# A change to a kernel

A Trainium2 kernel in raw Bass. Each change is traced through the code before it is run; then its result is given, and at the end why.

## The inputs

From the reference program:

~~~python
D_MODEL = 2048
BATCH = 1
SEQ = 256
DEPTH = 1
CHUNK = 64
D_MIX = D_MODEL
D_LRU = D_MIX // 2
D_CONV = D_MIX - D_LRU
LRU_HEADS = 16
LRU_HEAD_DIM = D_LRU // LRU_HEADS
LRU_C = 8.0
LRU_CONV_W = 4
CONF_GROUPS = 16
CONF_CONV_W = 31
N_GROUPS = 4
EXPERTS_PER_GROUP = 8
TOP_K = 2
D_EXPERT = D_MODEL // 4
LN_EPS = 1e-5
DN_ALPHA = (2 * DEPTH) ** 0.25
DN_BETA = (8 * DEPTH) ** -0.25
kernel_name = "hymba_rglru_conformer_hiermoe_deepnorm"
_drawn_inputs = setup_inputs
def setup_inputs(seed: int = 0) -> dict:
    key = jax.random.key(seed)
    ks = jax.random.split(key, 32)
    f32 = jnp.float32
    L = DEPTH
    G, E, F = N_GROUPS, EXPERTS_PER_GROUP, D_EXPERT
    def nrm(k, shape, scale):
        return jax.random.normal(k, shape, f32) * scale
    u = jax.random.uniform(ks[10], (L, D_LRU), f32, 0.9, 0.999)
    s = u ** (1.0 / LRU_C)
    return {
        "x": nrm(ks[0], (BATCH, SEQ, D_MODEL), 1.0),
        "ln_in_g": 1.0 + nrm(ks[1], (D_MODEL,), 0.02),
        "ln_in_b": nrm(ks[2], (D_MODEL,), 0.02),
        "w_in": nrm(ks[3], (L, D_MODEL, 2 * D_LRU + 2 * D_CONV), D_MODEL ** -0.5),
        "lru_conv_w": nrm(ks[4], (L, LRU_CONV_W, D_LRU), LRU_CONV_W ** -0.5),
        "lru_conv_b": nrm(ks[5], (L, D_LRU), 0.02),
        "lru_w_a": nrm(ks[6], (L, LRU_HEADS, LRU_HEAD_DIM, LRU_HEAD_DIM), LRU_HEAD_DIM ** -0.5),
        "lru_b_a": nrm(ks[7], (L, D_LRU), 0.02),
        "lru_w_x": nrm(ks[8], (L, LRU_HEADS, LRU_HEAD_DIM, LRU_HEAD_DIM), LRU_HEAD_DIM ** -0.5),
        "lru_b_x": nrm(ks[9], (L, D_LRU), 0.02),
        "lru_lambda": jnp.log(s) - jnp.log1p(-s),
        "conf_conv_w": nrm(ks[11], (L, CONF_CONV_W, D_CONV), CONF_CONV_W ** -0.5),
        "conf_conv_b": nrm(ks[12], (L, D_CONV), 0.02),
        "conf_ln_g": 1.0 + nrm(ks[13], (L, D_CONV), 0.02),
        "conf_ln_b": nrm(ks[14], (L, D_CONV), 0.02),
        "w_out": nrm(ks[15], (L, D_MIX, D_MODEL), D_MIX ** -0.5 * DN_BETA),
        "ln1_g": 1.0 + nrm(ks[16], (L, D_MODEL), 0.02),
        "ln1_b": nrm(ks[17], (L, D_MODEL), 0.02),
        "router_group_w": nrm(ks[18], (L, D_MODEL, G), D_MODEL ** -0.5),
        "router_group_b": nrm(ks[19], (L, G), 0.01),
        "router_expert_w": nrm(ks[20], (L, D_MODEL, G * E), D_MODEL ** -0.5),
        "router_expert_b": nrm(ks[21], (L, G * E), 0.01),
        "exp_w_gate": nrm(ks[22], (L, G, E, D_MODEL, F), D_MODEL ** -0.5),
        "exp_w_up": nrm(ks[23], (L, G, E, D_MODEL, F), D_MODEL ** -0.5),
        "exp_w_down": nrm(ks[24], (L, G, E, F, D_MODEL), F ** -0.5 * DN_BETA),
        "ln2_g": 1.0 + nrm(ks[25], (L, D_MODEL), 0.02),
        "ln2_b": nrm(ks[26], (L, D_MODEL), 0.02),
    }
def setup_inputs(seed=0):
    import zlib
    import numpy as np
    out = dict(_drawn_inputs(seed))
    spreads = {}
    factors = {'lru_b_a': 64.0,
     'lru_b_x': 64.0,
     'conf_conv_b': 4.98,
     'conf_ln_g': 7.349,
     'conf_ln_b': 20.042,
     'router_group_b': 21.624,
     'router_expert_b': 24.625,
     'ln2_g': 20.393,
     'ln2_b': 21.606,
     'lru_conv_b': 3.896}
    for name, (base, spread) in spreads.items():
        noise = np.random.default_rng([zlib.crc32(name.encode()), seed]).standard_normal(out[name].shape)
        drawn = base * np.exp(spread * noise) if base else spread * noise
        out[name] = __import__('jax').numpy.asarray(drawn.astype(out[name].dtype))
    for name, factor in factors.items():
        out[name] = (out[name] * factor).astype(out[name].dtype)
    return out
~~~

## The kernel

This version passes the check below. Parts that the changes do not touch are left out, as marked.

~~~python
from contextlib import ExitStack
import concourse.bass as bass
from concourse import mybir
D = 2048
SEQ = 256
P = 128
TT = SEQ // P
KD = D // P
HALF = D // 2
CT = HALF // P
LRU_TAPS = 4
CONF_TAPS = 31
HEAD = 64
GROUPS = 4
PER_GROUP = 8
EXPERTS = GROUPS * PER_GROUP
F = D // 4
SLOTS = 64
BLOCKS = SEQ // SLOTS
ITEMS = (2 * SEQ - 1) // (SLOTS + 1)
# ... lines 21 to 23 left out
RING = 8
# ... lines 25 to 28 left out
CHUNK = SLOT // KD
PAIRS = HALF // CHUNK
OUT_CHUNKS = D // CHUNK
GU_PIECES = 4
DOWN_PIECES = 2
KP = KD // GU_PIECES
PAIR = 2 * (GU_PIECES + DOWN_PIECES)
UNROLL = 2
BODY = UNROLL * PAIR
TURNS = BODY // RING
NPAIRS = EXPERTS // 2
# ... lines 40 to 46 stand in the diff
R_LCW = 0
R_LCB = R_LCW + LRU_TAPS * CT
R_BA, R_BX, R_LAM = R_LCB + CT, R_LCB + 2 * CT, R_LCB + 3 * CT
R_CCB, R_CLG, R_CLB = R_LCB + 4 * CT, R_LCB + 5 * CT, R_LCB + 6 * CT
# ... lines 51 to 59 stand in the diff
    f32r = mybir.dt.float32r
# ... lines 61 to 65 left out
    with ctx:
        def sb(name, shape, dt=f32):
            return ctx.enter_context(nc.sbuf_tensor(name, shape, dt))
        def sem(name):
            return ctx.enter_context(nc.semaphore(name))
# ... lines 71 to 84 left out
        ident = sb("ident", [P, P])
        mean_w = sb("mean_w", [P, P])
        before = sb("before", [P, P])
        ones = sb("ones", [P, P])
        slot_id = sb("slot_id", [P, BLOCKS, SLOTS])
        router_w = sb("router_w", [P, KD, GROUPS + EXPERTS])
        router_b = sb("router_b", [P, GROUPS + EXPERTS])
        eps = sb("eps", [P, 1])
        stats = sb("stats", [P, TT, 8, 6])
        moments = sb("moments", [P, TT, 2])
        rstd = sb("rstd", [P, TT])
        rank = sb("rank", [P, TT, EXPERTS])
        weight = sb("weight", [P, TT, EXPERTS])
        mask = sb("mask", [P, TT, EXPERTS])[:, :, :]
# ... lines 99 to 105 stand in the diff
        rt = sb("rt", [P, 512])
        psum = ctx.enter_context(nc.psum_tensor("psum", [P, 8, 512], f32))
        h_t = turned[:, :].rearrange("p (k t) -> p k t", k=KD)
        mix_t = region[:, :].rearrange("p (k t) -> p k t", k=KD)
        total = region[:, :].rearrange("p (t d) -> p t d", t=TT)
        h_in_t = mix_t
        gain1 = region[:, 0:D]
        shift1 = region[:, D:2 * D]
        gain2 = ring[:, LAST_SLOT, 0:D]
        shift2 = ring[:, LAST_SLOT, D:2 * D]
        part_hi = act_hi[:, :].rearrange("p (k t) -> p k t", k=KD)
        part_lo = act_lo[:, :].rearrange("p (k t) -> p k t", k=KD)
# ... lines 118 to 152 left out
        place = turned[:, 2560:3072].rearrange("p (a t) -> p a t", a=2)
        sig = turned[:, 3072:3328]
        hid = turned[:, 3328:3840].rearrange("p (a f) -> p a f", a=2)
        y_sb = scaling[:, 0:2048].rearrange("p (n c) -> p n c", n=4)
        hid_t = scaling[:, 2048:2560].rearrange("p (a c s) -> p a c s", a=2, c=2)
# ... lines 158 to 160 left out
        gain_here = [sem(f"gain_here{i}") for i in range(3)]
        chunk_here = [sem(f"chunk_here{s}") for s in range(RAW)]
        arrived = [sem(f"arrived{s}") for s in range(RING)]
# ... lines 164 to 169 left out
        var_ready = sem("var_ready")
        root_ready = sem("root_ready")
# ... lines 172 to 175 left out
        logits_t = sem("logits_t")
        logits_copied = sem("logits_copied")
# ... lines 178 to 180 left out
        hi_act = sem("hi_act")
        hi_vec = sem("hi_vec")
        h_lo_ready = sem("h_lo_ready")
# ... lines 184 to 213 left out
        h2t_act = sem("h2t_act")
        h2t_vec = sem("h2t_vec")
        logits_ready = sem("logits_ready")
# ... lines 217 to 223 left out
        xg_copied = sem("xg_copied")
# ... lines 225 to 235 left out
        added = sem("added")
        total_ready = sem("total_ready")
        i_gu = sem("i_gu")
        i_silu = sem("i_silu")
        i_hid = sem("i_hid")
        i_hid_turned = sem("i_hid_turned")
        i_hid_copied = sem("i_hid_copied")
        i_down = sem("i_down")
        i_y = sem("i_y")
        i_scattered = sem("i_scattered")
# ... lines 246 to 251 stand in the diff
        out_v = out.rearrange("b (t p) d -> (b t) p d", p=P)
# ... lines 253 to 258 left out
        down_slot = [ring[:, s, :].rearrange("p (c d) -> p c d", c=2) for s in range(RING)]
        raw_slot = [w_raw[:, s, :].rearrange("p (k c) -> p k c", k=KD) for s in range(RAW)]
        in_cols = [QUARTER_OF[q] * HALF + CHUNK * i for q, i in IN_ORDER]
        def chunk_no(q, i):
# ... lines 263 to 268 stand in the diff
        def split_part(w, j):
            return w[:, j % 2, :].rearrange("p (k c) -> p k c", k=KD if j < 2 * len(IN_ORDER) else CT)
# ... lines 271 to 274 left out
        def _(sp):
            for t in range(TT):
                sp.dma_start(rows[:, t, :], x_v[t]).then_inc(x_here[t], 16)
# ... lines 278 to 304 left out
            def load_body(g):
                for j in range(BODY):
# ... lines 307 to 316 left out
                    first, q = 2 * (g * UNROLL + j // PAIR), j % PAIR
# ... lines 318 to 324 left out
            def load_item(i):
                expert = sp.value_load(items[0:1, 1, bass.ds(i, 1)], min_val=0, max_val=EXPERTS - 1)
                for q in range(ITEM_PIECES):
                    if isinstance(i, int):
                        await_piece((LOOPS - 1) * UNROLL, BODY - RING + q)
                    elif q == 0:
                        sp.wait_ge(i_down, i)
                    load(q, q % GU_PIECES, expert, q >= GU_PIECES)
            sp.wait_ge(items_ready, 1)
            n_items = sp.value_load(items[0:1, 0, 0:1], min_val=0, max_val=ITEMS)
            with sp.If(n_items > 0):
                load_item(0)
# ... lines 337 to 349 stand in the diff
            nc.gpsimd.memset(before[:, :], 1.0).then_inc(zeroed, 1)
# ... lines 351 to 358 left out
            pool.dma_start(gain0, io["ln_in_g"].partition_broadcast(P)).then_inc(gain_here[0], 16)
            pool.dma_start(shift0, io["ln_in_b"].partition_broadcast(P)).then_inc(gain_here[0], 16)
# ... lines 361 to 383 left out
            def lower_w(j):
# ... lines 385 to 395 stand in the diff
            pool.wait_ge(mix_lo, 2)
            pool.dma_start(gain1, io["ln1_g"][0].partition_broadcast(P)).then_inc(gain_here[1], 16)
            pool.dma_start(shift1, io["ln1_b"][0].partition_broadcast(P)).then_inc(gain_here[1], 16)
            pool.wait_ge(gain_here[1], 32)
            for t in range(TT):
# ... lines 401 to 404 left out
                nc.gpsimd.tensor_tensor(rows[:, t, :], rows[:, t, :], shift1, ALU.add).then_inc(h2_ready, 1)
            for t in range(TT):
                pool.wait_ge(h2_ready, 2 * TT)
# ... lines 408 to 413 stand in the diff
                src = io[name]
# ... lines 415 to 417 left out
                act.dma_start(dst[r:r + n, :], src).then_inc(done, 16)
# ... lines 419 to 439 left out
            nc.scalar.copy(norm_p[:, :], psum[:, 3, 0:ROWS_N]).then_inc(norm_p_ready, 1)
            act.wait_ge(norm_p_ready, 1)
            def even_banks(dst, turned_sem, done, g, b, split=False):
                for f in range(0, 4 * TT, 2):
# ... lines 444 to 448 left out
                                                   scale=norm_p[:, g + kk:g + kk + 1])
# ... lines 450 to 456 stand in the diff
            upper_w(1)
            act.wait_ge(params_turned, 1)
            nc.scalar.copy(chan, psum[:, 7, 0:ROWS_A + TAP_ROWS]).then_inc(chan_ready, 1)
# ... lines 460 to 462 left out
            def conf_gate(i):
                act.wait_ge(w_used, 2 * chunk_no("gate", i) + 2)
                if i >= 2:
                    act.wait_ge(glu_ready, i - 1)
                nc.scalar.activation(conf_sig[:, i % 2], chunk_bank("gate", i), ACT.Sigmoid).then_inc(conf_sig_ready, 1)
            def lru_take(i):
# ... lines 469 to 472 left out
            def lru_gelu(i):
# ... lines 474 to 477 left out
            def lru_decays(i):
                act.wait_ge(gates_ready, i + 1)
                if i >= 1:
                    act.wait_ge(state_ready, i)
                for c in range(2):
                    cc = 2 * i + c
                    nc.scalar.activation(r_gate[:, c], psum[:, 4, c * SEQ:(c + 1) * SEQ], ACT.Sigmoid,
                                         bias=chan[:, R_BA + cc:R_BA + cc + 1]).then_inc(sca, 1)
                    nc.scalar.activation(i_gate[:, c], psum[:, 5, c * SEQ:(c + 1) * SEQ], ACT.Sigmoid,
                                         bias=chan[:, R_BX + cc:R_BX + cc + 1]).then_inc(sca, 1)
                if i == 0:
                    act.wait_ge(rates_ready, 1)
                act.wait_ge(sca, 6 * i + 4)
                for c in range(2):
                    cc = 2 * i + c
                    nc.scalar.activation(a_dec[:, c], r_gate[:, c], ACT.Exp, scale=decay[:, 7, cc:cc + 1]).then_inc(sca, 1)
                    nc.scalar.activation(a_th[:, c], r_gate[:, c], ACT.Tanh, scale=decay[:, 6, cc:cc + 1])
                act.wait_ge(sca, 6 * i + 6)
                nc.scalar.activation(a_sq, a_dec, ACT.Square).then_inc(decays_ready, 1)
# ... lines 497 to 514 stand in the diff
            upper_w(first_out + 1)
            lru_decays(3)
            lru_root(3)
            act.wait_ge(cvar_ready, 1)
            nc.scalar.activation(conf_rstd, psum[:, 7, 0:SEQ], ACT.Sqrt, bias=eps[:, 0:1]).then_inc(conf_root, 1)
# ... lines 520 to 526 left out
            for t in range(TT):
# ... lines 528 to 536 stand in the diff
                act.wait_ge(xg_gathered, n * QUARTERS + q + 1)
                bank = gather_bank(n, q)
                nc.scalar.copy(xg[:, q * 4:(q + 1) * 4, :], psum[:, bank, :].rearrange(
                    "p (k s) -> p k s", k=4)).then_inc(xg_copied, 1)
            def take_place(n, parity):
                act.wait_ge(place_turned, n + 1)
                nc.scalar.copy(place[:, parity, :], psum[:, 2, 0:SEQ]).then_inc(place_copied, 1)
            def silu(n, e):
                act.wait_ge(gu_used, (n * 2 + e + 1) * GU_PIECES)
                nc.scalar.activation(sig, psum[:, 1, 0:F // 2], ACT.Silu).then_inc(silu_done, 1)
# ... lines 547 to 552 left out
            with act.Fori(0, LOOPS) as g:
                for u in range(UNROLL):
# ... lines 555 to 563 left out
                    for i in range(4):
                        act.wait_ge(y_done, n * 4 + i + 1)
# ... lines 566 to 584 stand in the diff
        @block.vector
        def _(dve):
# ... lines 587 to 591 left out
            def link(ins):
                dve.wait_ge(vec, step(ins))
# ... lines 594 to 600 left out
            def standardise(t, n, src):
                dve.wait_ge(root_ready, n)
                link(V.reciprocal(rstd[:, t:t + 1], rstd[:, t:t + 1]))
                return V.tensor_scalar(out=src[:, t, :], in0=src[:, t, :], scalar1=moments[:, t, 0:1],
                                       scalar2=rstd[:, t:t + 1], op0=ALU.subtract, op1=ALU.mult)
# ... lines 606 to 608 left out
            for t in range(TT):
                standardise(t, t + 1, rows).then_inc(norm_ready, 1)
            def odd_banks(dst, turned_sem, done, g, b, split=False):
                for f in range(1, 4 * TT, 2):
                    dve.wait_ge(turned_sem, f + 1)
                    for k in range(4):
                        kk = 4 * (f % 4) + k
                        ins = V.tensor_scalar(out=dst[:, kk, (f // 4) * P:(f // 4 + 1) * P], in0=psum[:, 4 + f % 4, k * P:(k + 1) * P],
                                              scalar1=norm_p[:, g + kk:g + kk + 1], scalar2=norm_p[:, b + kk:b + kk + 1],
                                              op0=ALU.mult, op1=ALU.add)
# ... lines 619 to 628 stand in the diff
                m = step(V.tensor_tensor(rows[:, t, :], rows[:, t, :], gain0, ALU.mult))
# ... lines 630 to 668 left out
                V.tensor_tensor(glu[:, i % 2, :, CONF_TAPS - 1:], conf_sig[:, i % 2], chunk_bank("value", i), ALU.mult).then_inc(glu_ready, 1)
                dve.wait_ge(glu_ready, i + 1)
                return taps([conv[:, 2 * i + c] for c in range(2)], glu[:, i % 2], R_CCW, R_CCB, CONF_TAPS, i)
            def lru_conv(i):
# ... lines 673 to 675 left out
                for c in range(2):
# ... lines 677 to 679 left out
                    ins = V.scalar_tensor_tensor(out=a_in[:, b, c], in0=lru_in[:, b, c, k:k + SEQ],
# ... lines 681 to 692 stand in the diff
                    ins = V.tensor_tensor_scan(out=state[:, c], data0=a_dec[:, c], data1=drive[:, c], initial=0.0,
                                               op0=ALU.mult, op1=ALU.add)
                ins.then_inc(state_ready, 1)
                dve.wait_ge(state_ready, i + 1)
                dve.wait_ge(gelu_ready, i + 1)
                V.tensor_tensor(mix_t[:, 2 * i:2 * i + 2, :], state, gelu[:, b], ALU.mult).then_inc(lru_done, 1)
            def split_mix(first, n):
                part = (slice(None), slice(first, first + n))
                V.tensor_copy(part_hi[part], mix_t[part]).then_inc(mix_hi, 1)
                dve.wait_ge(mix_hi, mix_parts[0] + 1)
                mix_parts[0] += 1
                V.tensor_tensor(part_lo[part], mix_t[part], part_hi[part], ALU.subtract).then_inc(mix_lo, 1)
            mix_parts = [0]
            conf_conv(0)
# ... lines 707 to 725 stand in the diff
            split_mix(0, CT)
# ... lines 727 to 734 left out
            for n in range(OUT_CHUNKS):
                cols = slice(n * CHUNK, (n + 1) * CHUNK)
# ... lines 737 to 780 left out
            def pick_first(dst, src, top, n):
# ... lines 782 to 786 left out
                link(V.tensor_reduce(out=first, in_=cand[:, :, 0:n], axis=AX.X, op=ALU.min))
                link(V.tensor_tensor(dst, cand[:, :, 0:n], wide(first, n), ALU.is_equal))
            dve.wait_ge(gates_here, 16 * 8)
            dve.wait_ge(logits_ready, 1)
            link(V.tensor_tensor(logits, psum[:, 2, 0:TT * (GROUPS + EXPERTS)].rearrange("p (a b) -> p a b", a=TT),
                                 router_b[:, :].unsqueeze(1).to_broadcast([P, TT, GROUPS + EXPERTS]), ALU.add))
            link(V.tensor_reduce(out=top_g, in_=logits[:, :, 0:GROUPS], axis=AX.X, op=ALU.max))
            link(V.tensor_tensor(exp_in[:, :, 0:GROUPS], logits[:, :, 0:GROUPS], wide(top_g, GROUPS), ALU.subtract))
            pick_first(group, logits[:, :, 0:GROUPS], top_g, GROUPS)
            link(V.tensor_scalar(out=group, in0=group, scalar1=-1.0, scalar2=big, op0=ALU.add, op1=ALU.mult))
# ... lines 797 to 840 left out
            def add_round(n, r, bank=3, stat=False):
                t, q = r // 4, r % 4
                dve.wait_ge(scattered, n * ROUNDS + r + 1)
                dst = total[:, t, q * 512:(q + 1) * 512]
                V.tensor_tensor(dst, dst, psum[:, bank, :], ALU.add).then_inc(added, 1)
                if stat:
                    dve.wait_ge(added, n * ROUNDS + r + 1)
                    V.bn_stats(out=stats[:, t, q, :], in_=dst).then_inc(stat_done, 1)
# ... lines 849 to 884 left out
            body(0, first=True)
            with dve.Fori(1, LOOPS - 1) as g:
# ... lines 887 to 919 stand in the diff
                return nc.tensor.matmul(dst, lhs, rhs, start=first, stop=last)
            pe.wait_ge(consts, 1)
            pe.wait_ge(norm_here, 16 * 4)
            nc.tensor.transpose(psum[:, 3, 0:ROWS_N], raw_n[:, :], ident[0:ROWS_N, 0:ROWS_N]).then_inc(norm_turned, 1)
# ... lines 924 to 943 left out
            nc.tensor.transpose(psum[:, 7, ROWS_A + P:ROWS_A + TAP_ROWS], raw_t[0:n, 1, :], ident[0:n, 0:n]).then_inc(params_turned, 1)
            pe.wait_ge(hi_act, 4)
            pe.wait_ge(hi_vec, 4)
            def project(i):
                if i >= 4:
                    q, j = IN_ORDER[i - 4]
                    pe.wait_ge({"value": glu_ready, "gate": conf_sig_ready, "x": lru_in_ready, "g": gelu_ready}[q], j + 1)
                for c in range(2):
                    j = 2 * i + c
# ... lines 953 to 959 stand in the diff
                            ins = mm(psum[:, i % 4, c * SEQ:(c + 1) * SEQ], split_part(w, j)[:, k, :], part[:, k, :],
                                     n == 0 and k == 0, n == 2 and k == KD - 1)
                    ins.then_inc(w_used, 1)
            def lru_gates(i):
                pe.wait_ge(a_in_ready, i + 1)
                if i >= 1:
                    pe.wait_ge(decays_ready, i)
                for bank, w in ((4, w_a), (5, w_x)):
                    for c in range(2):
                        ins = mm(psum[:, bank, c * SEQ:(c + 1) * SEQ], w[:, 2 * i + c, :], a_in[:, i % 2, c], True, True)
                ins.then_inc(gates_ready, 1)
# ... lines 971 to 974 left out
            for i, (q, j) in enumerate(IN_ORDER):
                project(i)
# ... lines 977 to 986 stand in the diff
            pe.wait_ge(square_ready, 1)
            channel_mean(7, square).then_inc(cvar_ready, 1)
            for n in range(OUT_CHUNKS):
# ... lines 990 to 1001 left out
                for b in range(2):
# ... lines 1003 to 1014 left out
                                         b == 1 and m == 2 and k == CT - 1)
# ... lines 1016 to 1030 stand in the diff
            mm(psum[:, 0, EXPERTS:2 * EXPERTS], before[:, :], mask[:, 1], True, False)
            mm(psum[:, 0, EXPERTS:2 * EXPERTS], ones[:, :], mask[:, 0], False, True)
            mm(psum[:, 1, 0:EXPERTS], ones[:, :], mask[:, 0], True, False)
            mm(psum[:, 1, 0:EXPERTS], ones[:, :], mask[:, 1], False, True).then_inc(ranks_ready, 1)
            def gather(n, q):
                if q == 0:
                    pe.wait_ge(onehot_ready, 2 * n + 1)
                bank = gather_bank(n, q)
                if isinstance(n, int) and n == 0:
                    pe.wait_ge(h2_ready, 2 * TT)
                else:
                    pe.wait_ge(xg_copied, n * QUARTERS + q)
                for k in range(4):
                    kk = 4 * q + k
                    for t in range(TT):
                        ins = mm(psum[:, bank, k * P:(k + 1) * P], rows[:, t, kk * P:(kk + 1) * P], pick[:, t, :], t == 0, t == TT - 1)
                ins.then_inc(xg_gathered, 1)
            def turn_place(n):
                pe.wait_ge(onehot_ready, 2 * n + 2)
                for t in range(TT):
                    ins = nc.tensor.transpose(psum[:, 2, t * P:(t + 1) * P], pick_w[:, t, :], ident[:, :])
                ins.then_inc(place_turned, 1)
            def scatter_round(n, r, parity, bank=3):
                if r < 4:
                    pe.wait_ge(y_copied, n * 4 + r + 1)
                t, q = r // 4, r % 4
                mm(psum[:, bank, :], place[:, parity, t * P:(t + 1) * P], y_sb[:, q, :], True, True).then_inc(scattered, 1)
# ... lines 1058 to 1062 left out
            def gate_up(slot, k, kk, bank, cols):
                for b in range(2):
                    ins = mm(psum[b * SLOTS:(b + 1) * SLOTS, bank, :], xg[:, kk, cols],
                             gu_slot[slot][:, :, k, b * F // 2:(b + 1) * F // 2], kk == 0, kk == KD - 1)
                return ins
            def body(g, first=False):
                for u in range(UNROLL):
                    n = g * UNROLL + u
                    scatters = not (first and u == 0)
                    def here(q):
                        j = u * PAIR + q
# ... lines 1074 to 1088 stand in the diff
                                    pe.wait_ge(added, (n - 1) * ROUNDS + r)
# ... lines 1090 to 1098 left out
                    for q in range(DOWN_PIECES):
# ... lines 1100 to 1114 left out
                        else:
# ... lines 1116 to 1176 stand in the diff
          "exp_w_down", "ln2_g", "ln2_b"]
# ... lines 1178 to 1191 left out
~~~

## The check

Each version is built for the chip and then run in the instruction-level simulator with its race detector on. The run must end, and the outputs must be finite and agree with the reference within bounds. A version can fail by a data race, a semaphore race, a deadlock, NaN or inf, wrong values, a read of memory that it has not written, or a refusal by the build. The simulator fills memory that was never written with NaN and refuses most reads of bytes that still belong to an earlier tile.

## Change 1, to the kernel above

~~~diff
--- before.py
+++ after.py
@@ -40,7 +40,9 @@
 LOOPS = NPAIRS // UNROLL
 QUARTERS = 4
 ROUNDS = 8
+END_BANKS = (3, 0, 2)
 ITEM_PIECES = GU_PIECES + DOWN_PIECES
+VEC_COLS = 1088
 LAST_SLOT = 6
 N_G0, N_B0, N_G1, N_B1 = (i * KD for i in range(4))
 ROWS_N = 4 * KD
@@ -51,9 +53,8 @@
 ROWS_A = R_LCB + 7 * CT
 R_CCW = ROWS_A
 TAP_ROWS = CONF_TAPS * CT
-IN_ORDER = ([(q, i) for i in range(2) for q in ("value", "gate")]
-            + [(q, i + j) for i in range(2) for q, j in (("x", 0), ("g", 0), ("value", 2), ("gate", 2))]
-            + [("x", 2), ("g", 2), ("x", 3), ("g", 3)])
+IN_ORDER = [("value", 0), ("gate", 0), ("value", 1), ("gate", 1), ("x", 0), ("g", 0), ("value", 2), ("gate", 2),
+            ("value", 3), ("gate", 3), ("x", 1), ("g", 1), ("x", 2), ("g", 2), ("x", 3), ("g", 3)]
 QUARTER_OF = {"x": 0, "g": 1, "value": 2, "gate": 3}
 def build(nc, io, out):
     f32 = mybir.dt.float32
@@ -99,7 +100,7 @@
         items = sb("items", [1, 3, ITEMS + 1], i32)
         norm_p = sb("norm_p", [P, ROWS_N])
         raw_n = sb("raw_n", [ROWS_N, P])
-        router_t = sb("router_t", [GROUPS + EXPERTS, SEQ])
+        router_t = sb("router_t", [P, P])
         item_no = sb("item_no", [1, ITEMS + 1])
         flag_val = sb("flag_val", [1, 2, 3 * EXPERTS])
         flags = sb("flags", [1, 4, 3 * EXPERTS])
@@ -246,6 +247,10 @@
         i_added = sem("i_added")
         stat_done = sem("stat_done")
         last_step = sem("last_step")
+        gained = sem("gained")
+        pool_gained = sem("pool_gained")
+        rstd_ready = sem("rstd_ready")
+        pool_part = sem("pool_part")
         out_part = sem("out_part")
         stored = sem("stored")
         x_v = io["x"].rearrange("b (t p) d -> (b t) p d", p=P)
@@ -263,6 +268,8 @@
             return IN_ORDER.index((q, i))
         def chunk_bank(q, i):
             return psum[:, chunk_no(q, i) % 4, :].rearrange("p (a b) -> p a b", a=2)
+        def bank_part(f):
+            return slice(None), slice(4 * (f % 4), 4 * (f % 4) + 4), slice(f // 4 * P, (f // 4 + 1) * P)
         def raw_part(j):
             slot, b = raw_slot[j // 2 % RAW], j % 2
             return slot[:, :, b * P:(b + 1) * P] if j < 2 * len(IN_ORDER) else slot[:, b * CT:(b + 1) * CT, :]
@@ -337,13 +344,15 @@
             await_piece((LOOPS - 1) * UNROLL, BODY - RING + LAST_SLOT)
             sp.dma_start(gain2, io["ln2_g"][0].partition_broadcast(P)).then_inc(gain_here[2], 16)
             sp.dma_start(shift2, io["ln2_b"][0].partition_broadcast(P)).then_inc(gain_here[2], 16)
-            with sp.Fori(1, ITEMS) as i:
-                with sp.If(n_items > i):
-                    load_item(i)
-            for t in range(TT):
-                sp.wait_ge(out_part, t + 1)
-                sp.dma_start(out_v[t], total[:, t, :]).then_inc(stored, 16)
-            sp.wait_ge(stored, 16 * TT)
+            with sp.If(n_items > 1):
+                with sp.Fori(1, ITEMS) as i:
+                    with sp.If(n_items > i):
+                        load_item(i)
+            for t, cols, part, n in ((0, slice(0, D), out_part, 1), (1, slice(0, VEC_COLS), out_part, 2),
+                                     (1, slice(VEC_COLS, D), pool_part, 1)):
+                sp.wait_ge(part, n)
+                sp.dma_start(out_v[t][:, cols], total[:, t, cols]).then_inc(stored, 16)
+            sp.wait_ge(stored, 16 * 3)
         @block.gpsimd
         def _(pool):
             nc.gpsimd.memset(ident[:, :], 0.0)
@@ -385,11 +394,10 @@
                 pool.wait_ge(w_hi_ready, j + 1)
                 nc.gpsimd.tensor_tensor(split_part(w_lo, j), raw_part(j), split_part(w_hi, j), ALU.subtract).then_inc(w_lo_ready, 1)
             lower_w(0)
-            for f in range(4 * TT):
-                pool.wait_ge(hi_vec if f % 2 else hi_act, f // 2 + 1)
-                t, ks = f // 4, slice(4 * (f % 4), 4 * (f % 4) + 4)
-                ins = nc.gpsimd.tensor_tensor(part_lo[:, ks, t * P:(t + 1) * P], h_in_t[:, ks, t * P:(t + 1) * P],
-                                              part_hi[:, ks, t * P:(t + 1) * P], ALU.subtract)
+            for f in range(0, 4 * TT, 2):
+                pool.wait_ge(hi_act, f // 2 + 1)
+                part = bank_part(f)
+                ins = nc.gpsimd.tensor_tensor(part_lo[part], h_in_t[part], part_hi[part], ALU.subtract)
             ins.then_inc(h_lo_ready, 1)
             for j in range(1, 2 * (len(IN_ORDER) + OUT_CHUNKS)):
                 lower_w(j)
@@ -408,6 +416,16 @@
                 ins = nc.gpsimd.tensor_scalar(out=total[:, t, :], in0=rows[:, t, :], scalar1=ALPHA, scalar2=0.0,
                                               op0=ALU.mult, op1=ALU.add)
             ins.then_inc(total_ready, 1)
+            rest = total[:, TT - 1, VEC_COLS:]
+            pool.wait_ge(gain_here[2], 32)
+            pool.wait_ge(var_ready, 3 * TT)
+            pool.wait_ge(rstd_ready, 1)
+            nc.gpsimd.tensor_scalar(out=rest, in0=rest, scalar1=moments[:, TT - 1, 0:1], scalar2=rstd[:, TT - 1:TT],
+                                    op0=ALU.subtract, op1=ALU.mult).then_inc(pool_gained, 1)
+            pool.wait_ge(pool_gained, 1)
+            nc.gpsimd.tensor_tensor(rest, rest, gain2[:, VEC_COLS:], ALU.mult).then_inc(pool_gained, 1)
+            pool.wait_ge(pool_gained, 2)
+            nc.gpsimd.tensor_tensor(rest, rest, shift2[:, VEC_COLS:], ALU.add).then_inc(pool_part, 1)
         @block.scalar
         def _(act):
             def load_rows(dst, name, r, n, done):
@@ -450,7 +468,7 @@
                     ins.then_inc(done, 1)
                     if split:
                         act.wait_ge(done, f // 2 + 1)
-                        part = (slice(None), slice(4 * (f % 4), 4 * (f % 4) + 4), slice(f // 4 * P, (f // 4 + 1) * P))
+                        part = bank_part(f)
                         nc.scalar.copy(part_hi[part], dst[part]).then_inc(hi_act, 1)
             upper_w(0)
             even_banks(h_in_t, h_turned, ht_act, N_G0, N_B0, split=True)
@@ -497,18 +515,18 @@
             def lru_root(i):
                 act.wait_ge(gap_ready, i + 1)
                 nc.scalar.activation(a_th, a_sq, ACT.Sqrt).then_inc(scale_ready, 1)
-            behind = {5: (conf_gate, 0), 9: (conf_gate, 1), 11: (lru_take, 0), 13: (lru_gelu, 0), 17: (conf_gate, 2),
-                      18: (lru_decays, 0), 19: (lru_take, 1), 21: (lru_gelu, 1), 23: (lru_root, 0), 24: (lru_decays, 1),
-                      25: (conf_gate, 3), 26: (lru_root, 1), 27: (lru_take, 2), 29: (lru_gelu, 2), 31: (lru_take, 3)}
+            behind = {5: [(conf_gate, 0)], 9: [(conf_gate, 1)], 11: [(lru_take, 0)], 13: [(lru_gelu, 0)],
+                      17: [(conf_gate, 2)], 18: [(lru_decays, 0)], 21: [(conf_gate, 3)],
+                      23: [(lru_take, 1), (lru_root, 0)], 25: [(lru_gelu, 1)], 26: [(lru_decays, 1)],
+                      27: [(lru_take, 2)], 29: [(lru_root, 1)], 30: [(lru_decays, 2)],
+                      31: [(lru_take, 3), (lru_gelu, 2)]}
             for j in range(2, 2 * len(IN_ORDER)):
                 upper_w(j)
-                if j in behind:
-                    work, i = behind[j]
+                for work, i in behind.get(j, []):
                     work(i)
-            lru_decays(2)
+            lru_root(2)
             act.wait_ge(centred, 1)
             nc.scalar.activation(square, conv, ACT.Square).then_inc(square_ready, 1)
-            lru_root(2)
             first_out = 2 * len(IN_ORDER)
             upper_w(first_out)
             lru_gelu(3)
@@ -528,9 +546,11 @@
                 act.wait_ge(var_ready, TT + t + 1)
                 nc.scalar.activation(rstd[:, t:t + 1], moments[:, t, 1:2], ACT.Sqrt, bias=eps[:, 0:1]).then_inc(root_ready, 1)
             even_banks(h_t, h2_turned, h2t_act, N_G1, N_B1)
-            for t in range(TT):
-                act.wait_ge(logits_t, t + 1)
-                nc.scalar.copy(router_t[:, t * P:(t + 1) * P], psum[0:GROUPS + EXPERTS, t, 0:P]).then_inc(logits_copied, 1)
+            act.wait_ge(logits_t, 1)
+            for t in range(TT):
+                at = slice(t * SLOTS, t * SLOTS + GROUPS + EXPERTS)
+                ins = nc.scalar.copy(router_t[at, :], psum[at, t, 0:P])
+            ins.then_inc(logits_copied, 1)
             act.wait_ge(exps_in, 1)
             nc.scalar.activation(rt[:, 480:490], rt[:, 470:480], ACT.Exp).then_inc(exps_ready, 1)
             def take_quarter(n, q):
@@ -566,19 +586,26 @@
                         nc.scalar.copy(y_sb[:, i], psum[:, 4 + i, :]).then_inc(y_copied, 1)
             act.wait_ge(items_ready, 1)
             n_items = act.value_load(items[0:1, 0, 0:1], min_val=0, max_val=ITEMS)
-            with act.Fori(0, ITEMS) as i:
-                with act.If(n_items > i):
-                    act.wait_ge(i_gu, i + 1)
-                    nc.scalar.activation(sig, psum[:, 1, 0:F // 2], ACT.Silu).then_inc(i_silu, 1)
+            def item(i):
+                act.wait_ge(i_gu, i + 1)
+                nc.scalar.activation(sig, psum[:, 1, 0:F // 2], ACT.Silu).then_inc(i_silu, 1)
+                act.wait_ge(i_hid_turned, i + 1)
+                nc.scalar.copy(hid_t[:, 0], psum[:, 2, 0:2 * P].rearrange("p (c s) -> p c s", c=2)).then_inc(i_hid_copied, 1)
+                with act.If(n_items > i + 1):
                     for q in range(QUARTERS):
                         take_quarter(NPAIRS + 1 + i, q)
-                    act.wait_ge(i_hid_turned, i + 1)
-                    nc.scalar.copy(hid_t[:, 0], psum[:, 2, 0:2 * P].rearrange("p (c s) -> p c s", c=2)).then_inc(i_hid_copied, 1)
-                    act.wait_ge(i_down, i + 1)
-                    for b in range(2):
-                        ins = nc.scalar.copy(y_sb[:, b], psum[:, 4 + b, :])
-                    ins.then_inc(i_y, 1)
+                act.wait_ge(i_down, i + 1)
+                for b in range(2):
+                    ins = nc.scalar.copy(y_sb[:, b], psum[:, 4 + b, :])
+                ins.then_inc(i_y, 1)
+                with act.If(n_items > i + 1):
                     take_place(NPAIRS + 1 + i, 0)
+            with act.If(n_items > 0):
+                item(0)
+            with act.If(n_items > 1):
+                with act.Fori(1, ITEMS) as i:
+                    with act.If(n_items > i):
+                        item(i)
             for t in range(TT):
                 act.wait_ge(var_ready, 2 * TT + t + 1)
                 nc.scalar.activation(rstd[:, t:t + 1], moments[:, t, 1:2], ACT.Sqrt, bias=eps[:, 0:1]).then_inc(root_ready, 1)
@@ -619,10 +646,15 @@
                     ins.then_inc(done, 1)
                     if split:
                         dve.wait_ge(done, f // 2 + 1)
-                        part = (slice(None), slice(4 * (f % 4), 4 * (f % 4) + 4), slice(f // 4 * P, (f // 4 + 1) * P))
+                        part = bank_part(f)
                         V.tensor_copy(part_hi[part], dst[part]).then_inc(hi_vec, 1)
             dve.wait_ge(norm_p_ready, 1)
             odd_banks(h_in_t, h_turned, ht_vec, N_G0, N_B0, split=True)
+            dve.wait_ge(hi_vec, 4)
+            for f in range(1, 4 * TT, 2):
+                part = bank_part(f)
+                ins = V.tensor_tensor(part_lo[part], h_in_t[part], part_hi[part], ALU.subtract)
+            ins.then_inc(h_lo_ready, 1)
             dve.wait_ge(gain_here[0], 32)
             dve.wait_ge(norm_ready, TT)
             for t in range(TT):
@@ -681,12 +713,14 @@
                                                  scalar=chan[:, R_LCW + k * CT + cc:R_LCW + k * CT + cc + 1],
                                                  in1=a_in[:, b, c], op0=ALU.mult, op1=ALU.add)
                 ins.then_inc(a_in_ready, 1)
-            def lru_back(i):
+            def lru_drive(i):
                 b = i % 2
                 dve.wait_ge(decays_ready, i + 1)
                 dve.wait_ge(a_in_ready, i + 1)
                 V.scalar_tensor_tensor(out=a_sq, in0=a_sq, scalar=1.0, in1=a_th, op0=ALU.add, op1=ALU.mult).then_inc(gap_ready, 1)
                 link(V.tensor_tensor(drive, i_gate, a_in[:, b], ALU.mult))
+            def lru_back(i):
+                b = i % 2
                 dve.wait_ge(scale_ready, i + 1)
                 link(V.tensor_tensor(drive, drive, a_th, ALU.mult))
                 for c in range(2):
@@ -707,19 +741,23 @@
             conf_conv(1)
             lru_conv(0)
             conf_conv(2)
+            lru_drive(0)
             lru_conv(1)
             lru_back(0)
-            lru_back(1)
             m = conf_conv(3)
             dve.wait_ge(vec, m)
             V.tensor_copy(decay[:, 0, 0:1], conv[:, CT - 1, 0:1]).then_inc(conv_ready, 1)
             lru_conv(2)
+            lru_drive(1)
+            lru_back(1)
+            lru_drive(2)
             lru_conv(3)
             dve.wait_ge(mean_ready, 1)
             for c in range(CT):
                 ins = V.tensor_tensor(conv[:, c], conv[:, c], psum[:, 6, 0:SEQ], ALU.subtract)
             ins.then_inc(centred, 1)
             lru_back(2)
+            lru_drive(3)
             lru_back(3)
             dve.wait_ge(w_used, 2 * len(IN_ORDER))
             dve.wait_ge(lru_done, PAIRS)
@@ -887,33 +925,46 @@
                 body(g)
             body(LOOPS - 1, last=True)
             for r in range(ROUNDS):
-                add_round(NPAIRS - 1, r, bank=r % 4, stat=True)
+                add_round(NPAIRS - 1, r, bank=END_BANKS[r % 3], stat=True)
             dve.wait_ge(items_ready, 1)
             n_items = dve.value_load(items[0:1, 0, 0:1], min_val=0, max_val=ITEMS)
-            with dve.Fori(0, ITEMS) as i:
-                with dve.If(n_items > i):
+            def item(i):
+                with dve.If(n_items > i + 1):
                     dve.wait_ge(place_turned, NPAIRS + 1 + i)
                     item_hots(i + 1)
-                    dve.wait_ge(i_silu, i + 1)
-                    V.tensor_tensor(hid[:, 0], sig, psum[:, 1, F // 2:F], ALU.mult).then_inc(i_hid, 1)
-                    for r in range(4):
-                        t, half = r // 2, r % 2
-                        dve.wait_ge(i_scattered, i * 4 + r + 1)
-                        dst = total[:, t, :].rearrange("p (b h c) -> p b h c", b=2, h=2)[:, :, half, :]
-                        bank = 6 - 2 * (r % 2)
-                        V.tensor_tensor(dst, dst, psum[:, bank:bank + 2, :], ALU.add).then_inc(i_added, 1)
-                        dve.wait_ge(i_added, i * 4 + r + 1)
-                        for b in range(2):
-                            V.bn_stats(out=stats[:, t, 2 * b + half, :], in_=dst[:, b, :]).then_inc(stat_done, 1)
+                dve.wait_ge(i_silu, i + 1)
+                V.tensor_tensor(hid[:, 0], sig, psum[:, 1, F // 2:F], ALU.mult).then_inc(i_hid, 1)
+                for r in range(4):
+                    t, half = r // 2, r % 2
+                    dve.wait_ge(i_scattered, i * 4 + r + 1)
+                    dst = total[:, t, :].rearrange("p (b h c) -> p b h c", b=2, h=2)[:, :, half, :]
+                    bank = 6 - 2 * (r % 2)
+                    V.tensor_tensor(dst, dst, psum[:, bank:bank + 2, :], ALU.add).then_inc(i_added, 1)
+                    dve.wait_ge(i_added, i * 4 + r + 1)
+                    for b in range(2):
+                        V.bn_stats(out=stats[:, t, 2 * b + half, :], in_=dst[:, b, :]).then_inc(stat_done, 1)
+            with dve.If(n_items > 0):
+                item(0)
+            with dve.If(n_items > 1):
+                with dve.Fori(1, ITEMS) as i:
+                    with dve.If(n_items > i):
+                        item(i)
             V.tensor_copy(count[:, 0:1], count[:, 0:1]).then_inc(last_step, 1)
             dve.wait_ge(last_step, 1)
             for t in range(TT):
                 aggregate(t, 4)
             dve.wait_ge(gain_here[2], 32)
-            for t in range(TT):
-                link(standardise(t, 2 * TT + t + 1, total))
-                link(V.tensor_tensor(total[:, t, :], total[:, t, :], gain2, ALU.mult))
-                V.tensor_tensor(total[:, t, :], total[:, t, :], shift2, ALU.add).then_inc(out_part, 1)
+            dve.wait_ge(var_ready, 3 * TT)
+            for t, cols in ((0, slice(0, D)), (1, slice(0, VEC_COLS))):
+                V.scalar_tensor_tensor(out=total[:, t, cols], in0=total[:, t, cols], scalar=moments[:, t, 0:1],
+                                       in1=gain2[:, cols], op0=ALU.subtract, op1=ALU.mult).then_inc(gained, 1)
+                if t == 0:
+                    dve.wait_ge(root_ready, 3 * TT)
+                    V.reciprocal(rstd[:, :], rstd[:, :]).then_inc(rstd_ready, 1)
+                    dve.wait_ge(rstd_ready, 1)
+                dve.wait_ge(gained, t + 1)
+                V.scalar_tensor_tensor(out=total[:, t, cols], in0=total[:, t, cols], scalar=rstd[:, t:t + 1],
+                                       in1=shift2[:, cols], op0=ALU.mult, op1=ALU.add).then_inc(out_part, 1)
         @block.tensor
         def _(pe):
             def mm(dst, lhs, rhs, first, last):
@@ -953,7 +1004,7 @@
                     pe.wait_ge(w_hi_ready, j + 1)
                     for n, (w, part) in enumerate(((w_hi, part_hi), (w_hi, part_lo), (w_lo, part_hi))):
                         if n == 1 and j == 0:
-                            pe.wait_ge(h_lo_ready, 1)
+                            pe.wait_ge(h_lo_ready, 2)
                         if n == 2:
                             pe.wait_ge(w_lo_ready, j + 1)
                         for k in range(KD):
@@ -977,10 +1028,9 @@
                 if (q, j) == ("gate", 2):
                     pe.wait_ge(gates_here, 16 * 8)
                     lru_gates(0)
-                elif (q, j) == ("value", 3):
-                    lru_gates(1)
+                elif q == "g" and 1 <= j < 3:
+                    lru_gates(j)
                 elif (q, j) == ("x", 3):
-                    lru_gates(2)
                     pe.wait_ge(conv_ready, 1)
                     channel_mean(6, conv).then_inc(mean_ready, 1)
             lru_gates(3)
@@ -1016,15 +1066,16 @@
                     ins.then_inc(w_used, 1)
             n = GROUPS + EXPERTS
             turn_rows(norm_ready, TT, h2_turned)
-            for t in range(TT):
-                pe.wait_ge(h2t_act, 2 * t + 2)
-                pe.wait_ge(h2t_vec, 2 * t + 2)
-                for k in range(KD):
-                    ins = mm(psum[0:n, t, 0:P], router_w[:, k, :], h_t[:, k, t * P:(t + 1) * P], k == 0, k == KD - 1)
-                ins.then_inc(logits_t, 1)
-            for t in range(TT):
-                pe.wait_ge(logits_copied, t + 1)
-                ins = nc.tensor.transpose(psum[:, 2, t * n:(t + 1) * n], router_t[:, t * P:(t + 1) * P], ident[0:n, 0:n])
+            for k in range(KD):
+                if k % 4 == 0:
+                    pe.wait_ge(h2t_vec if k // 4 % 2 else h2t_act, k // 8 + 3)
+                for t in range(TT):
+                    ins = mm(psum[t * SLOTS:t * SLOTS + n, t, 0:P], router_w[:, k, :], h_t[:, k, t * P:(t + 1) * P], k == 0, k == KD - 1)
+            ins.then_inc(logits_t, 1)
+            pe.wait_ge(logits_copied, 1)
+            for t in range(TT):
+                at = slice(t * SLOTS, t * SLOTS + n)
+                ins = nc.tensor.transpose(psum[:, 2, t * n:(t + 1) * n], router_t[at, :], ident[at, at])
             ins.then_inc(logits_ready, 1)
             pe.wait_ge(masks_ready, 1)
             mm(psum[:, 0, 0:EXPERTS], before[:, :], mask[:, 0], True, True)
@@ -1074,15 +1125,26 @@
                         s = j % RING
                         pe.wait_ge(arrived[s], g * TURNS * 32 + 32 * (j // RING + 1))
                         return s
-                    pe.wait_ge(xg_copied, (n + 1) * QUARTERS)
+                    starts = first and u == 0
+                    if starts:
+                        gather(0, 0)
+                        gather(0, 1)
+                    else:
+                        pe.wait_ge(xg_copied, (n + 1) * QUARTERS)
                     for e in range(2):
                         if e == 1:
                             pe.wait_ge(hid_ready, n * 2 + 1)
                         for q in range(GU_PIECES):
                             s = here(e * GU_PIECES + q)
+                            if starts and e == 0:
+                                pe.wait_ge(xg_copied, q + 1)
                             for k in range(KP):
                                 ins = gate_up(s, k, q * KP + k, 1, slice(e * SLOTS, (e + 1) * SLOTS))
                             ins.then_inc(gu_used, 1)
+                            if starts and e == 0 and q < 2:
+                                gather(0, q + 2)
+                            elif starts and e == 0 and q == 2:
+                                turn_place(0)
                             if scatters:
                                 r = e * 4 + q
                                 if not (isinstance(g, int) and n == 1 and r == 0):
@@ -1116,61 +1178,66 @@
                             for i in range(4):
                                 down(0, i)
                                 down(1, i).then_inc(y_done, 1)
-            for q in range(QUARTERS):
-                gather(0, q)
-            turn_place(0)
             body(0, first=True)
             with pe.Fori(1, LOOPS) as g:
                 body(g)
             pe.wait_ge(xg_copied, (NPAIRS + 1) * QUARTERS)
             pe.wait_ge(place_copied, NPAIRS + 1)
-            for r in range(ROUNDS):
-                if r == 3:
-                    pe.wait_ge(added, (NPAIRS - 1) * ROUNDS)
-                elif r > 3:
-                    pe.wait_ge(added, (NPAIRS - 1) * ROUNDS + r - 3)
-                scatter_round(NPAIRS - 1, r, (UNROLL - 1) % 2, bank=r % 4)
-            pe.wait_ge(added, NPAIRS * ROUNDS)
             pe.wait_ge(items_ready, 1)
             n_items = pe.value_load(items[0:1, 0, 0:1], min_val=0, max_val=ITEMS)
-            with pe.Fori(0, ITEMS) as i:
-                with pe.If(n_items > i):
-                    def item_here(q):
-                        pe.wait_ge(arrived[q], i * 32 + 32 * LOOPS * TURNS + 32)
-                        return q
-                    for q in range(GU_PIECES):
-                        s = item_here(q)
-                        for k in range(KP):
-                            ins = gate_up(s, k, q * KP + k, 1, slice(0, SLOTS))
+            def item_gate_up(i, q):
+                pe.wait_ge(arrived[q], i * 32 + 32 * LOOPS * TURNS + 32)
+                for k in range(KP):
+                    ins = gate_up(q, k, q * KP + k, 1, slice(0, SLOTS))
+                if q == GU_PIECES - 1:
                     ins.then_inc(i_gu, 1)
+            def item_rest(i):
+                pe.wait_ge(i_hid, i + 1)
+                for c in range(2):
+                    ins = nc.tensor.transpose(psum[:, 2, c * P:(c + 1) * P], hid[:, 0, c * P:(c + 1) * P], ident[:, :])
+                ins.then_inc(i_hid_turned, 1)
+                with pe.If(n_items > i + 1):
                     for q in range(QUARTERS):
                         gather(NPAIRS + 1 + i, q)
-                    pe.wait_ge(i_hid, i + 1)
+                pe.wait_ge(i_hid_copied, i + 1)
+                for q in range(DOWN_PIECES):
+                    s = GU_PIECES + q
+                    pe.wait_ge(arrived[s], i * 32 + 32 * LOOPS * TURNS + 32)
                     for c in range(2):
-                        ins = nc.tensor.transpose(psum[:, 2, c * P:(c + 1) * P], hid[:, 0, c * P:(c + 1) * P], ident[:, :])
-                    ins.then_inc(i_hid_turned, 1)
-                    pe.wait_ge(i_hid_copied, i + 1)
-                    for q in range(DOWN_PIECES):
-                        s = item_here(GU_PIECES + q)
-                        for c in range(2):
-                            for h in range(2):
-                                for b in range(2):
-                                    col = (2 * b + h) * 512
-                                    ins = mm(psum[b * SLOTS:(b + 1) * SLOTS, 4 + h, :], hid_t[:, 0, c, q * SLOTS:(q + 1) * SLOTS],
-                                             down_slot[s][:, c, col:col + 512], q == 0 and c == 0, q == 1 and c == 1)
-                    ins.then_inc(i_down, 1)
-                    pe.wait_ge(i_y, i + 1)
-                    for r in range(4):
-                        t, half = r // 2, r % 2
-                        if r >= 2:
-                            pe.wait_ge(i_added, i * 4 + r - 1)
-                        for b in range(2):
-                            ins = mm(psum[:, 6 - 2 * (r % 2) + b, :], place[b * SLOTS:(b + 1) * SLOTS, 0, t * P:(t + 1) * P],
-                                     y_sb[b * SLOTS:(b + 1) * SLOTS, half, :], True, True)
-                        ins.then_inc(i_scattered, 1)
+                        for h in range(2):
+                            for b in range(2):
+                                col = (2 * b + h) * 512
+                                ins = mm(psum[b * SLOTS:(b + 1) * SLOTS, 4 + h, :], hid_t[:, 0, c, q * SLOTS:(q + 1) * SLOTS],
+                                         down_slot[s][:, c, col:col + 512], q == 0 and c == 0, q == 1 and c == 1)
+                ins.then_inc(i_down, 1)
+                pe.wait_ge(i_y, i + 1)
+                for r in range(4):
+                    t, half = r // 2, r % 2
+                    if r >= 2:
+                        pe.wait_ge(i_added, i * 4 + r - 1)
+                    for b in range(2):
+                        ins = mm(psum[:, 6 - 2 * (r % 2) + b, :], place[b * SLOTS:(b + 1) * SLOTS, 0, t * P:(t + 1) * P],
+                                 y_sb[b * SLOTS:(b + 1) * SLOTS, half, :], True, True)
+                    ins.then_inc(i_scattered, 1)
+                with pe.If(n_items > i + 1):
                     turn_place(NPAIRS + 1 + i)
                     pe.wait_ge(xg_copied, (NPAIRS + 2) * QUARTERS + i * QUARTERS)
                     pe.wait_ge(i_added, i * 4 + 4)
+            for q in range(GU_PIECES):
+                for r in (2 * q, 2 * q + 1):
+                    pe.wait_ge(added, (NPAIRS - 1) * ROUNDS + max(r - 2, 0))
+                    scatter_round(NPAIRS - 1, r, (UNROLL - 1) % 2, bank=END_BANKS[r % 3])
+                with pe.If(n_items > 0):
+                    item_gate_up(0, q)
+            with pe.If(n_items > 0):
+                pe.wait_ge(added, NPAIRS * ROUNDS)
+                item_rest(0)
+            with pe.If(n_items > 1):
+                with pe.Fori(1, ITEMS) as i:
+                    with pe.If(n_items > i):
+                        for q in range(GU_PIECES):
+                            item_gate_up(i, q)
+                        item_rest(i)
 INPUTS = ["x", "ln_in_g", "ln_in_b", "w_in", "lru_conv_w", "lru_conv_b", "lru_w_a", "lru_b_a", "lru_w_x", "lru_b_x",
           "lru_lambda", "conf_conv_w", "conf_conv_b", "conf_ln_g", "conf_ln_b", "w_out", "ln1_g", "ln1_b",
           "router_group_w", "router_group_b", "router_expert_w", "router_expert_b", "exp_w_gate", "exp_w_up",
~~~

### Trace

1. Hunks in order.
- Constants: `END_BANKS`, `VEC_COLS`; `IN_ORDER` moves value/gate 3 ahead of x/g 1.
- `router_t` becomes [128,128]; four semaphores added; `bank_part` helper.
- SP: item loop guarded; three stores, on `out_part` 1, 2 and `pool_part` 1.
- Pool: `part_lo` for even f only; tail of `total` for t=1, columns 1088 up.
- Act: `behind` as lists, `lru_root(2)` earlier, router copies at partitions 0 and 64, item body reordered.
- DVE: odd `part_lo`, `lru_drive` split off `lru_back`, add banks 3,0,2, items, fused final norm.
- PE: `h_lo_ready` 2, gate order, router matmuls and transposes, gathers inside body 0, scatters interleaved with item 0.

2. `part_lo`. Pool takes f=0,2,4,6 after `hi_act` 1..4; DVE takes 1,3,5,7 after `wait_ge(hi_vec, 4)`. Each increments `h_lo_ready` once on its last subtract. PE waits for 2, which only both can supply. The parts are disjoint, so this closes.

3. Projection banks. The new order is v0,gate0,v1,gate1,x0,g0,v2,gate2,v3,gate3,x1,g1,x2,g2,x3,g3. `project(i)` uses bank i%4 and waits for the consumer of i-4: i=8 on `lru_in_ready` 1, i=10 on `glu_ready` 3, i=12 on `glu_ready` 4, i=14 on `lru_in_ready` 2, i=15 on `gelu_ready` 2. Every value is that of the chunk being overwritten.

4. Can Act, DVE and PE form a cycle? At j=18 Act waits for gates 0, which need `lru_conv(0)`, fed by the take at 11. At 21, `conf_gate(3)` is chunk 9 and waits for `w_used` 20 and `glu_ready` 2, both reachable. At 23 `lru_take(1)` waits for chunk 10; its glu 3 was fed at 17. `lru_root(0)` needs `gap_ready` 1 from `lru_drive(0)`, which stands before `lru_conv(1)`. At 26 `lru_decays(1)` needs gates 2, which follow `g` 1 and need `a_in_ready` 2; the take at 23 feeds that. `state_ready` 1 needs root 0 and gelu 0, both past.

5. Later trips. `lru_take(2)` at 27 feeds `lru_conv(2)`, after which `lru_drive(1)` gives `gap_ready` 2 for `lru_root(1)` at 29. `lru_decays(2)` at 30 needs gates 3, whose PE waits are `a_in_ready` 3 and `decays_ready` 2, and `state_ready` 2, whose gelu 1 ran at 25. After the loop, root 2 needs drive 2, fed at 30; `centred` needs `lru_conv(3)`, fed at 31. Decays 3 needs `lru_back(2)`, with gelu 2 and root 2 issued. No cycle appears in the printed waits; the bodies of take and gelu are left out.

6. Single buffers. `drive` is rewritten by `lru_drive(2)` after `lru_back(1)` waited for `state_ready` 2. `a_in[0]` is rewritten by `lru_conv(2)` after `lru_drive(0)`, whose `decays_ready` 1 implies gates 0 finished. `a_in[1]` is rewritten after `lru_drive(1)`. `a_th` is rewritten in decays only past `state_ready`, so the scale has been consumed.

7. Router matmuls. k=0 waits for `h2t_act` 3, the third even bank (t=1, f=4). k=4 waits for `h2t_vec` 3, k=8 for act 4, k=12 for vec 4. The groups use banks 0 and 1, so neither `first_mm` clears the other. Outputs start at partitions 0 and 64 with 36 rows, and Act copies exactly those rows; unwritten rows of `router_t` are never read.

8. Router transposes. `router_t[at, :]` with `ident[at, at]` starts at row 0, then row 64, both into bank 2, columns 0:36 and 36:72. The diagonal block is an identity. Is this a bank conflict? The Trainium skill's PSUM page warns that writes from different row tiles into one bank and quadrant can collide on the chip. Nothing stands between these two; the item scatters instead give each row half its own bank. The TensorE page also says MATMULs start and complete in program order, but start about 4 ns apart on disjoint row groups, so it does not remove the hazard. For the check, both writes come from one engine's queue and cover disjoint columns, so no bytes race. Whether its detector models row tiles is not shown. This stays open as a real risk.

9. Body 0 start. PE issues gathers 0 and 1, then gate_up q waits for `xg_copied` q+1. Gathers 2 and 3 follow q=0 and 1, and `turn_place(0)` follows q=2. Act's quarters need only `xg_gathered`, so progress holds. For n=0 all four gathers formerly ran with no copy wait between them, so their banks had to be distinct; the definition of `gather_bank` is left out, so separation from bank 1 cannot be proved.

10. Final scatters. r=0,1,2 go to banks 3,0,2 after `added` 120; `xg_copied` and `place_copied` free banks 0 and 2. r=3 waits for 121, r=4 for 122, r=7 for 125, each the add of round r-3. DVE uses the same `END_BANKS[r % 3]`. Item gate_up uses bank 1, and the hidden transpose in bank 2 comes after `added` 128.

11. Items. For i=0, DVE makes new one-hots after `place_turned` 17 if n_items>1. PE transposes hid, gathers 17, waits for the hid copy; Act copies hid first and then the quarters, matching. Act refills xg after `i_gu`, so gate_up has read it. `turn_place(17)` comes after the scatters in PE order, so Act's rewrite of `place[:,0]` is safe. Act, DVE and PE use `n_items > i + 1`, so the last item skips producer and consumer together; the `xg_copied` target 72+4i matches one more set of quarters. With n_items=0 every branch is skipped.

12. Final norm. DVE computes (x-mean)*gain2, then *rstd + shift2, waiting for `gained` 1 and 2. Pool computes (x-mean)*rstd, *gain2, +shift2 with `pool_gained` 1 and 2 between. Pool waits for `var_ready` 6, `rstd_ready` 1 and `gain_here[2]` 32. `var_ready` follows the statistics of `total`, so the last adds are done. Column ranges 0:1088 and 1088:2048 are disjoint, all in SBUF. Three stores count 48.

13. Weighing. Counts, orders and arithmetic close. The riskiest new access is the row-64 transpose into bank 2 beside the row-0 one; `pe.wait_ge(logits_copied, 1)` orders its source, and disjoint columns keep its bytes apart, though the silicon warning remains. If the detector counts row tiles, a PSUM conflict would come first. The forecast is a narrow pass.

Verdict before the run: it passes the check (chance of passing: 60 in 100).

### Result

The version failed with a data race.

~~~text
PsumBankConflict: PSUM bank conflict (core 0): PE WRITE(psum) and the earlier PE WRITE(psum) both use PSUM bank 2, partitions 0-31, and nothing orders them: the earlier instruction is PE instruction #2437 and engine PE is only synchronized with PE instructions through #2436. PSUM collision: two Tensor Engine matmuls from different row tiles (stationary operands at SBUF partitions 0 and 64, tiling mode 64x128) write the same PSUM bank quadrant (partitions 0-127 and 0-127) without ordering. The PE array runs different row tiles of one tiling mode concurrently; on trn2 this is NRT error 1004 (PSUM_COLLISION) at 4 or more fp32 columns per matmul and silently wrong sums at 1-2 columns.
Prior Instruction I-5381 :  PE Matmult wait:S[logits_copied]>=1 out=[dt.float32@psum_set+1024:[[4096, 128], [1, 36]]] in=[dt.float32@ident_set:[[128, 36], [1, 36]], dt.float32@router_t_set:[[128, 36], [1, 128]]] start_tensor_calc=True stop_tensor_calc=True is_transpose=True tile_size=(64, 128) tile_position=(0, 0) 
Current Instruction I-5382 :  PE Matmult out=[dt.float32@psum_set+1060:[[4096, 128], [1, 36]]] in=[dt.float32@ident_set+8256:[[128, 36], [1, 36]], dt.float32@router_t_set+8192:[[128, 36], [1, 128]]] start_tensor_calc=True stop_tensor_calc=True is_transpose=True tile_size=(64, 128) tile_position=(64, 0)  update:S[logits_ready]++1
~~~

## Trying a fix

Step 8 found this hazard. I-5381 and I-5382 are the two router transposes, row tiles 0 and 64, both into bank 2. The first has no increment that PE could await, hence "synchronized ... through #2436". A repair has to make PE await #2437's completion; reusing `logits_t` needs no new bank.

~~~diff
--- before.py
+++ after.py
@@ -1076,6 +1076,8 @@
             for t in range(TT):
                 at = slice(t * SLOTS, t * SLOTS + n)
-                ins = nc.tensor.transpose(psum[:, 2, t * n:(t + 1) * n], router_t[at, :], ident[at, at])
-            ins.then_inc(logits_ready, 1)
+                if t > 0:
+                    pe.wait_ge(logits_t, t + 1)
+                nc.tensor.transpose(psum[:, 2, t * n:(t + 1) * n], router_t[at, :], ident[at, at]).then_inc(
+                    logits_t if t < TT - 1 else logits_ready, 1)
             pe.wait_ge(masks_ready, 1)
             mm(psum[:, 0, 0:EXPERTS], before[:, :], mask[:, 0], True, True)
~~~

The matmuls leave `logits_t` at 1; the first transpose raises it to 2, and PE waits for 2 before the row-64 transpose. Act's wait for 1 precedes `logits_copied`, so the extra increment follows it. `logits_ready` still rises once, after both transposes. The item scatters already separate row tiles by bank. The remaining risk is a later fault in body 0, where `gather_bank` is left out, or in the reordered items and final norm. A pass is more likely than not. Chance of passing: 73 in 100.

The patched version passed the check.

The pass confirms that awaiting the first transpose through `logits_t` ends the conflict; the patched version was not run on a chip. This cures the fault: the same wait keeps the two row tiles apart in the array. It gives up only the overlap of the two transposes; both stay in bank 2, and the DVE read stays as it was. The wait was not the only possible repair, as "has to" claims: outputs in different banks, as in the item scatters, would also keep the two row tiles from colliding. The forecast's worries about body 0, the items and the final norm did not come true in this check.

## Why change 1 failed

The Trainium skill's PSUM page decides the case: TensorE writes from different row tiles of one tiling mode into one bank and quadrant need software to order them, even at disjoint columns. Before the change `router_t[:, t * P:(t + 1) * P]` started at partition 0 for both t, so both transposes used one row tile and queue order sufficed. The page records such collisions on trn2 chips, though not for this kernel.

The trace in hindsight. Step 8 found the exact pair and rule, then left them open: "Whether its detector models row tiles is not shown." Step 13 turned that into a narrow pass with "disjoint columns keep its bytes apart". The forecast leaned on the check counting only shared bytes, though the page cited in step 8 goes by bank and quadrant. Step 8 had even noted that the item scatters give each row half its own bank, which pointed the same way.

Steps 4 and 5 tie `state_ready` of a pair to the gelu of the same pair, but `lru_back(i)` increments `state_ready` before it waits for `gelu_ready` i + 1, so of DVE's own gelu waits only those for earlier pairs stand before it. The slip asks for more than DVE's own waits do and hides no cycle. Step 9's doubt about `gather_bank` named no conflict, and the patched version passes with those gathers unchanged.

To carry over. When a change puts TensorE transposes or matmuls of one tiling mode in different row tiles, for example by starting their operands at partitions 0 and 64, check that their outputs share no quadrant of a PSUM bank or that a wait or an explicit drain orders them; disjoint columns and queue order are not enough.
